# A change to a kernel

A Trainium2 kernel in raw Bass. Each change is traced through the code before it is run; then its result is given, and at the end why.

## The inputs

From the reference program:

~~~python
D_MODEL = 1024
BATCH = 1
SEQ = 512
DEPTH = 2
DEC_BATCH = 1
DEC_SEQ = 32
PAST_LEN = 1024
CHUNK = 64
HEAD_DIM = 64
H_RET = 4
H_GLA = 4
H_ATT = 8
W_RET = H_RET * HEAD_DIM
W_GLA = H_GLA * HEAD_DIM
W_ATT = H_ATT * HEAD_DIM
MIX_WIDTH = W_RET + W_GLA + W_ATT
GLA_RANK = 16
GLA_TAU = 16.0
BAND_CHUNKS = 8
ATT_REACH = BAND_CHUNKS * CHUNK
REL_MAX = 256
N_REL = CHUNK + REL_MAX
D_FF = 4 * D_MODEL
ROPE_BASE = 10000.0
EPS = 1e-6
IN_COLS = 4 * W_RET + 4 * W_GLA + GLA_RANK + 3 * W_ATT
kernel_name = 'hybrid_stream_encoder_step'
_drawn_inputs = setup_inputs
def setup_inputs(seed: int = 0) -> dict:
    key = jax.random.key(seed)
    ks = jax.random.split(key, 20)
    f32 = jnp.float32
    nrm = lambda k, shape, s: jax.random.normal(k, shape, f32) * s
    cache_rows = min(ATT_REACH, PAST_LEN)
    return {
        'x_prompt': nrm(ks[0], (BATCH, SEQ, D_MODEL), 1.0),
        'x_sample': nrm(ks[1], (DEC_BATCH, DEC_SEQ, D_MODEL), 1.0),
        'state_ret': nrm(ks[2], (DEPTH, DEC_BATCH, H_RET, HEAD_DIM, HEAD_DIM), 0.5),
        'state_gla': nrm(ks[3], (DEPTH, DEC_BATCH, H_GLA, HEAD_DIM, HEAD_DIM), 0.5),
        'cache_attn_k': nrm(ks[4], (DEPTH, DEC_BATCH, cache_rows, H_ATT, HEAD_DIM), 1.0),
        'cache_attn_v': nrm(ks[5], (DEPTH, DEC_BATCH, cache_rows, H_ATT, HEAD_DIM), 1.0),
        'norm1_w': 1.0 + nrm(ks[6], (DEPTH, D_MODEL), 0.02),
        'norm2_w': 1.0 + nrm(ks[7], (DEPTH, D_MODEL), 0.02),
        'final_norm_w': 1.0 + nrm(ks[8], (D_MODEL,), 0.02),
        'w_in': nrm(ks[9], (DEPTH, D_MODEL, IN_COLS), D_MODEL ** -0.5),
        'w_gla_a2': nrm(ks[10], (DEPTH, GLA_RANK, W_GLA), GLA_RANK ** -0.5),
        'b_gla_a': nrm(ks[11], (DEPTH, W_GLA), 0.1),
        'ret_gn_w': 1.0 + nrm(ks[12], (DEPTH, W_RET), 0.02),
        'gla_norm_w': 1.0 + nrm(ks[13], (DEPTH, W_GLA), 0.02),
        'rel_bias': nrm(ks[14], (DEPTH, H_ATT, N_REL), 0.1),
        'w_out': nrm(ks[15], (DEPTH, MIX_WIDTH, D_MODEL), MIX_WIDTH ** -0.5),
        'w_up': nrm(ks[16], (DEPTH, D_MODEL, D_FF), D_MODEL ** -0.5),
        'w_down': nrm(ks[17], (DEPTH, D_FF, D_MODEL), D_FF ** -0.5),
    }
def setup_inputs(seed=0):
    import zlib
    import numpy as np
    out = dict(_drawn_inputs(seed))
    spreads = {}
    factors = {'final_norm_w': 2.998, 'ret_gn_w': 7.366, 'gla_norm_w': 7.392, 'rel_bias': 5.682}
    for name, (base, spread) in spreads.items():
        noise = np.random.default_rng([zlib.crc32(name.encode()), seed]).standard_normal(out[name].shape)
        drawn = base * np.exp(spread * noise) if base else spread * noise
        out[name] = __import__('jax').numpy.asarray(drawn.astype(out[name].dtype))
    for name, factor in factors.items():
        out[name] = (out[name] * factor).astype(out[name].dtype)
    return out
~~~

## The kernel

This version passes the check below. Parts that the changes do not touch are left out, as marked.

~~~python
from contextlib import ExitStack
import numpy as np
import concourse.bass as bass
from concourse import mybir
P = 128
D = 1024
KC = D // P
TP, TS = 512, 32
T = TP + TS
HT = T // 2
L = 2
HD = 64
CH = 64
NC = TP // CH
NT = TP // P
# ... lines 16 to 19 left out
RAW, SPL = 4, 2
N_IN, N_OUT = 28, KC
# ... lines 22 to 32 left out
GK, GQ, GV, RK, RQ, RV, AQ, GATE = 0, 2, 4, 6, 8, 10, 12, 24
GLA, RET = 0, 1
# ... lines 35 to 86 left out
def hybrid_encoder(nc, x, wu, w_low, a2, small, wf, bias, bias_s, st_ret, st_gla, ck, cv,
# ... lines 88 to 90 left out
    with ctx:
# ... lines 92 to 99 left out
        raw = [sb(f"raw{i}", [P, D]) for i in range(RAW)]
# ... lines 101 to 103 left out
        xhi, xlo = sb("xhi", [P, KC, T], F32R), sb("xlo", [P, KC, T], F32R)
# ... lines 105 to 120 left out
        ym, yv, yl, yr, yn = (sb(n, [P, NT + 1]) for n in ("ym", "yv", "yl", "yr", "yn"))
# ... lines 122 to 129 left out
        F = [at(f"F{i}", [P, PW], zone + (4 + i) * Z) for i in range(2)]
# ... lines 131 to 141 left out
        S = at("S", [P, 2, NC + 1, HD], o + 14848)
        Ss = at("Ss", [P, 2, 2, HD], o + 19456)
# ... lines 144 to 150 left out
        vtk = [at(f"vtk{i}", [P, 5, P], o + 2560 * i) for i in range(2)]
        ktk = [at(f"ktk{i}", [P, 5, P], o + 5120 + 2560 * i) for i in range(2)]
# ... lines 153 to 161 left out
        PS = ctx.enter_context(nc.psum_tensor("PS", [P, 8, 512], F32))
        def halves(t):
            return t[:, :].rearrange("p (a b) -> p a b", a=2)
        sems = {}
        def sem(name):
# ... lines 167 to 178 stand in the diff
            "w_in0", "w_in1", "w_in2", "w_in3", "w_hi", "w_lo", "unit_done", "unit_read",
            "pe_low", "low_read", "pe_rms", "pe_z", "z_act", "z_min", "cum_ready",
            "r2_steps", "lev_x", "lev_f", "qk_pool", "qk_dve", "pe_lev", "lev_read",
            "pe_diag", "diag_read", "qe_act", "qe_dve", "kd_arg", "kd_act", "kd_ready", "dec_ready",
            "pe_tok", "tok_read", "pe_kv", "state_ready", "state_s_ready", "pe_out", "out_act", "out_dve",
            "pe_out_s", "outs_act", "outs_dve", "centred", "gn_var", "gn_act", "gn_done",
            "pe_back", "back_read", "rot_ready", "ret_scaled", "o_cleared", "s_cleared",
            "pe_heads", "heads_act", "heads_dve", "pe_score", "score_dve", "max_ready", "exp_done", "norm_done",
            "pe_score_s", "score_s_dve", "exp_s", "norm_s", "pe_turn", "turned", "pe_turn_s", "turned_s",
            "pe_pv", "pv_act", "pv_dve", "pe_pv_s", "pvs_act", "pvs_dve",
            "gate_act", "gate_dve", "cat_dve", "cat_hi", "cat_lo", "relu_ready", "z_hi", "z_lo", "out_dma", "stored0", "stored1", "dve_link", "act_link", "pool_link",
        ]
        for n in names:
            sem(n)
        layer_sems = [sems[n] for n in names]
        assert [s.num for s in layer_sems] == list(range(layer_sems[0].num, layer_sems[0].num + len(names)))
        def small_loads(sp, l, done):
            sp.dma_start(sm[:, :], small[l, :, :]).then_inc(done, 16)
            sp.dma_start(low_sb[:, :, 0:16], w_low[l, :, :, :]).then_inc(done, 16)
            sp.dma_start(a2_sb[:, :], a2[l, :, :]).then_inc(done, 16)
        nc.scalar.preload_act_table_set("natural_log_exp_and_others")
        xin = [at(f"xin{i}", [P, D], arena + 4096 * i) for i in range(5)]
        with nc.Block() as block:
            @block.sync
            def _(sp):
                for half, done in enumerate((x_in0, x_in1)):
                    c = slice(half * 512, (half + 1) * 512)
                    for i in range(NT):
                        sp.dma_start(xin[i][:, c], x[i * P:(i + 1) * P, c]).then_inc(done, 16)
                    sp.dma_start(xin[4][0:TS, c], x[TP:T, c]).then_inc(done, 16)
# ... lines 209 to 225 stand in the diff
                nc.gpsimd.memset(ones[:, :], 1.0).then_inc(const_set, 1)
                nc.gpsimd.memset(low_sb[:, :, :], 0.0).then_inc(const_set, 1)
                pool.wait_ge(const_set, 3)
# ... lines 229 to 231 left out
            def _(pe):
                pe.wait_ge(const_set, 4)
                pe.wait_ge(x_in0, 16 * (NT + 1))
                for kc in range(KC):
                    b = 2 * (kc % 4)
# ... lines 237 to 250 stand in the diff
                    nc.vector.tensor_copy(h[:, kc, TP:T], PS[:, b + 1, 0:TS]).then_inc(once_dve, 1)
                dve.wait_ge(first_split, 1)
                nc.vector.tensor_tensor(wlo[0][:, :], raw[0][:, :], f32(whi[0][:, :]), ALU.subtract) \
                    .then_inc(first_split, 1)
        with nc.Fori(0, L) as layer:
            with nc.Block() as block:
                @block.sync
                def _(sp):
                    def load(n, j):
                        if not (isinstance(n, int) and n == RAW):
                            sp.wait_ge(sems["w_lo"], n - RAW)
                        sp.dma_start(raw[j][:, :], wu[layer * UNITS + n, :, :]).then_inc(sems[f"w_in{j}"], 16)
                    def state_in(kind):
                        if kind == RET:
                            sp.wait_ge(sems["state_s_ready"], 2)
                            sp.wait_ge(sems["outs_dve"], 2)
                            sp.wait_ge(sems["out_dma"], 16 * 4)
                        src = (st_gla, st_ret)[kind]
                        for g in range(2):
                            sp.dma_start(Ss[:, g, 0, :], src[layer, g, :, :]).then_inc(sems["state_in"], 16)
                    def band_in(u):
                        if u == 0:
                            sp.wait_ge(sems["rot_ready"], 4)
                            sp.wait_ge(sems["pe_tok"], 4)
                        for p in range(2):
                            if u >= 1:
                                sp.wait_ge(sems["score_dve"], 4 * (2 * (u - 1) + p + 1))
                            sp.dma_start(Bh[p][:, :], bias[layer, 2 * u + p, :, :]).then_inc(sems[f"bias_in{p}"], 16)
                        if u >= 2:
                            sp.wait_ge(sems["pe_heads"], u - 1)
                            sp.wait_ge(sems["pe_pv_s"], u - 1)
                        cols = slice(u * P, (u + 1) * P)
                        for dst, src in ((ckb, ck), (cvb, cv)):
                            sp.dma_start(dst[u % 2][:, :, :], src[layer, :, cols].rearrange("(j p) c -> p j c", p=P)) \
                                .then_inc(sems[f"cache_in{u % 2}"], 16)
# ... lines 286 to 298 stand in the diff
                            load(i * RAW + j, j)
                    small_loads(sp, layer + 1, sems["small_in"])
                @block.gpsimd
                def _(pool):
# ... lines 303 to 308 left out
                    nc.gpsimd.memset(S[:, :, 0, :], 0.0).then_inc(sems["s_cleared"], 1)
# ... lines 310 to 332 left out
                    with pool.Fori(0, GROUPS) as g:
                        for m in range(KC):
                            pool.wait_ge(sems["unit_read"], g * N_MLP + (N_IN + N_OUT + KC + m + 1))
# ... lines 336 to 338 left out
                def _(act):
# ... lines 340 to 342 left out
                        ins.then_inc(sems["act_link"], 1)
                        act.wait_ge(sems["act_link"], links[0])
# ... lines 345 to 350 stand in the diff
                    def xhi_tile(kc, w):
                        nc.scalar.activation(xhi[:, kc, :], h[:, kc, :], ACT.Copy, scale=sm[:, w + kc:w + kc + 1]) \
                            .then_inc(sems["x_hi"], 1)
                    def squares(kc):
                        if kc >= 2:
                            act.wait_ge(sems["ss_ready"], kc - 1)
# ... lines 357 to 365 stand in the diff
                        if what == "rms":
                            act.wait_ge(sems["ms_ready"], 1)
                            link(nc.scalar.activation(nt[0][:, :], ssum[:, :], ACT.Ln))
                            nc.scalar.activation(nt[0][:, :], nt[0][:, :], ACT.Exp, scale=-0.5) \
                                .then_inc(sems["newton_act"], 1)
                        elif what == "z":
# ... lines 372 to 377 left out
                            link(nc.scalar.activation(f, f, ACT.Exp, scale=-1.0))
                            nc.scalar.activation(f, f, ACT.Ln, bias=1.0).then_inc(sems["z_act"], 1)
                        elif what == "cum":
# ... lines 381 to 383 left out
                            for g in range(2):
                                nc.scalar.activation(dec[:, g, 0:NC], gb[:, g * T + CH - 1:g * T + TP:CH], ACT.Exp,
                                                     scale=1.0 / 16)
                                ins = nc.scalar.activation(dec[:, g, NC:NC + 1], gb[:, (g + 1) * T - 1:(g + 1) * T],
                                                           ACT.Exp, scale=1.0 / 16)
# ... lines 389 to 394 left out
                        elif what == "tok":
                            _, kind, kv = st
                            n = TOK.index((kind, kv))
                            dst = (vtok, ktok)[kv == "k"]
# ... lines 399 to 404 left out
                        elif what == "out":
                            act.wait_ge(sems["pe_out"], st[1] + 1)
                            if st[1] == RET:
                                act.wait_ge(sems["back_read"], 2)
                            for p in range(2):
                                o_v = O[:, 0:16 * HD].rearrange("p (a b c) -> p a b c", b=2, c=HD)[:, :, p, :]
                                ins = nc.scalar.activation(o_v, PS[:, M0 + p, :].rearrange("p (a c) -> p a c", c=HD), ACT.Copy)
                            ins.then_inc(sems["out_act"], 1)
                            act.wait_ge(sems["out_dve"], 2 * (st[1] + 1))
                            if st[1] == RET:
                                act.wait_ge(sems["centred"], 1)
                            nc.scalar.activation(osq[:, 0:16 * HD], O[:, 0:16 * HD], ACT.Square).then_inc(sems["gn_act"], 1)
                        elif what == "out_s":
                            act.wait_ge(sems["o_cleared"], 1)
                            act.wait_ge(sems["pe_out_s"], st[1] + 1)
                            nc.scalar.activation(O[0:TS, 16 * HD:], PS[0:TS, M0, 0:256], ACT.Copy) \
                                .then_inc(sems["outs_act"], 1)
                            act.wait_ge(sems["outs_dve"], 2 * (st[1] + 1))
                            if st[1] == RET:
                                act.wait_ge(sems["centred"], 2)
                            nc.scalar.activation(osq[:, 16 * HD:], O[:, 16 * HD:], ACT.Square).then_inc(sems["gn_act"], 1)
                        elif what == "gn":
                            act.wait_ge(sems["gn_var"], st[1] + 1)
# ... lines 428 to 439 stand in the diff
                            for g in range(2):
                                j = 2 * (1 - kind) + g
                                nc.scalar.activation(oT[j][:, 0:TP], PS[:, M0 + g, :], ACT.Copy)
                                ins = nc.scalar.activation(oT[j][:, TP:T], PS[:, M0 + 2, g * TS:(g + 1) * TS], ACT.Copy)
                                ins.then_inc(sems["back_read"], 1)
                        elif what == "heads":
                            u = st[1]
                            act.wait_ge(sems["pe_heads"], u + 1)
                            if u >= 2:
                                act.wait_ge(sems["pe_pv_s"], u - 1)
                                act.wait_ge(sems[f"stored{u % 2}"], 64 * (u // 2))
# ... lines 451 to 453 left out
                            nc.scalar.activation(vtk[s][:, 0:NT, :], PS[:, M0, :].rearrange("p (i c) -> p i c", c=P), ACT.Copy)
                            nc.scalar.activation(vtk[s][0:TS, NT, :], PS[0:TS, M0 + 2, 0:P], ACT.Copy)
# ... lines 456 to 467 stand in the diff
                            for i in range(NT):
                                r = Pr[p][:, P_OFF[i]:P_OFF[i] + (i + 1) * P]
                                ins = nc.scalar.activation(r, r, ACT.Exp, bias=mx[:, p, i:i + 1], accum_out=rs[:, p, i:i + 1])
                            ins.then_inc(sems["exp_done"], 1)
                        elif what == "score_s":
                            act.wait_ge(sems["score_s_dve"], 2 * (st[1] + 1))
                            nc.scalar.activation(Prs[:, :], Prs[:, :], ACT.Exp, bias=mxs[:, 0:1], accum_out=rss[:, 0:1]) \
                                .then_inc(sems["exp_s"], 1)
                        elif what == "turn":
                            _, u, p = st
                            n = 2 * u + p
                            if n == 0:
                                act.wait_ge(sems["out_dma"], 16 * 8)
# ... lines 481 to 483 left out
                            for b in range(3):
                                c0, c1 = TURN_COLS[b]
                                nc.scalar.activation(PT[p][:, c0:c1], PS[:, M0 + b, 0:c1 - c0], ACT.Copy) \
                                    .then_inc(sems["turned"], 1)
                        elif what == "turn_s":
                            u = st[1]
                            act.wait_ge(sems["pe_turn_s"], u + 1)
                            nc.scalar.activation(PTs[:, 0:NT, :], PS[:, M0 + 3, 0:256].rearrange("p (j c) -> p j c", c=64), ACT.Copy)
                            nc.scalar.activation(PTs[0:TS, NT, :], PS[0:TS, M0 + 3, 256:320], ACT.Copy) \
                                .then_inc(sems["turned_s"], 1)
                        elif what == "pv":
                            u = st[1]
                            act.wait_ge(sems["pe_pv"], u + 1)
                            nc.scalar.activation(zhi[:, 4 + u, 0:TP], PS[:, M0 + 0, :], ACT.Copy).then_inc(sems["pv_act"], 1)
                        elif what == "pv_s":
                            u = st[1]
                            act.wait_ge(sems["pe_pv_s"], u + 1)
                            nc.scalar.activation(zhi[:, 4 + u, TP:T], PS[:, M0 + 3, 0:TS], ACT.Copy).then_inc(sems["pvs_act"], 1)
# ... lines 502 to 510 left out
                    def late_f(which):
                        if which == 0:
                            nc.scalar.activation(qe_g[:, :], gb[:, :], ACT.Exp, scale=1.0 / 16).then_inc(sems["qe_act"], 1)
                        else:
                            act.wait_ge(sems["kd_arg"], 1)
                            nc.scalar.activation(F[0][:, :], F[0][:, :], ACT.Exp, scale=1.0 / 16).then_inc(sems["kd_act"], 1)
                    def new_x(m):
                        act.wait_ge(sems["unit_read"], N_IN + m + 1)
# ... lines 519 to 521 left out
                        nc.scalar.activation(sq[m % 2][:, :], h[:, m, :], ACT.Square).then_inc(sems["squared"], 1)
                    def relu(k, g):
# ... lines 524 to 531 left out
                        nc.scalar.activation(zhi[:, k, :], r[:, :], ACT.Copy).then_inc(sems["z_hi"], 1)
# ... lines 533 to 540 left out
                    def gate_exp(j):
                        act.wait_ge(sems["gate_dve"], 2 * j + 1)
                        nc.scalar.activation(sq[j % 2][:, :], sq[j % 2][:, :], ACT.Exp).then_inc(sems["gate_act"], 1)
                    def gate_out(j):
                        act.wait_ge(sems["cat_dve"], j + 1)
                        nc.scalar.activation(zhi[:, j, :], G[j][:, :], ACT.Copy).then_inc(sems["cat_hi"], 1)
# ... lines 547 to 575 left out
                    for j in range(1, RAW):
                        act.wait_ge(sems[f"w_in{j}"], 16 * (UNITS // RAW))
                    act.wait_ge(sems["out_dma"], 16 * 8)
                    for s in range(2):
                        act.wait_ge(sems[f"stored{s}"], 64 * 2)
                @block.vector
                def _(dve):
# ... lines 583 to 587 left out
                    def rest(n, g=0):
                        dve.wait_ge(sems["w_hi"], g * N_MLP + n)
                        nc.vector.tensor_tensor(wlo[n % SPL][:, :], raw[n % RAW][:, :], f32(whi[n % SPL][:, :]),
                                                ALU.subtract).then_inc(sems["w_lo"], 1)
                    def xlo_tile(kc, w, count):
                        dve.wait_ge(sems["x_hi"], count)
                        nc.vector.scalar_tensor_tensor(xlo[:, kc, :], h[:, kc, :], sm[:, w + kc:w + kc + 1],
                                                       f32(xhi[:, kc, :]), ALU.mult, ALU.subtract) \
                            .then_inc(sems["x_lo"], 1)
# ... lines 597 to 601 left out
                    def add_square(kc):
                        dve.wait_ge(sems["squared"], kc + 1)
                        if kc == 0:
                            nc.vector.tensor_copy(ssum[:, :], sq[0][:, :]).then_inc(sems["ss_ready"], 1)
                        else:
                            dve.wait_ge(sems["ss_ready"], kc)
                            nc.vector.tensor_tensor(ssum[:, :], ssum[:, :], sq[kc % 2][:, :], ALU.add) \
# ... lines 609 to 617 stand in the diff
                    def unit_out(n):
                        src = PS[:, bank(n):bank(n) + 2, 0:HT]
                        dve.wait_ge(sems["unit_done"], n + 1)
                        if n == 0:
                            dve.wait_ge(sems["rstd_ready"], 1)
                        if n == RQ:
                            dve.wait_ge(sems["rot_ready"], 2)
                        def out(dst, by):
                            return nc.vector.tensor_tensor(dst, src, by, ALU.mult)
                        if n in (GQ, GQ + 1):
                            d = gq[:, (n - GQ) * T:(n - GQ + 1) * T].rearrange("p (a b) -> p a b", a=2)
                            ins = nc.vector.scalar_tensor_tensor(d, src, HD ** -0.5, halves(rstd), ALU.mult, ALU.mult)
                        elif n in (RK, RQ):
                            if n == RK:
                                link(nc.vector.tensor_tensor(nt[0][:, :], cos_sb[:, :], rstd[:, :], ALU.mult))
                                link(nc.vector.tensor_tensor(nt[1][:, :], sin_sb[:, :], rstd[:, :], ALU.mult))
                            link(out(halves(rot[0]), halves(nt[0])))
                            ins = out(halves(rot[1]), halves(nt[1]))
                        elif n in (RK + 1, RQ + 1):
                            link(out(halves(sq[0]), halves(nt[1])))
                            ins = out(halves(sq[1]), halves(nt[0]))
                        elif n >= GATE:
                            ins = out(halves(G[n - GATE]), halves(rstd))
                        elif n >= AQ:
                            u, which = divmod(n - AQ, 3)
                            d = halves(qkv[u % 2][which])
                            if which == 0:
                                ins = nc.vector.scalar_tensor_tensor(d, src, HD ** -0.5, halves(rstd), ALU.mult, ALU.mult)
                            else:
                                ins = out(d, halves(rstd))
                        else:
                            d, first = {0: (gk, GK), 1: (gk, GK), 4: (gv, GV), 5: (gv, GV), 10: (rv, RV), 11: (rv, RV)}[n]
                            ins = out(d[:, (n - first) * T:(n - first + 1) * T].rearrange("p (a b) -> p a b", a=2),
                                      halves(rstd))
                        ins.then_inc(sems["unit_read"], 1)
                    def rotary(first, g):
                        dst = rk if first == RK else rq
# ... lines 655 to 689 left out
                    def stage(st):
                        what = st[0]
                        if what == "rms":
# ... lines 693 to 695 left out
                            rest(2)
# ... lines 697 to 704 left out
                            unit_out(0)
                            unit_out(1)
                        elif what == "z":
                            g = st[1]
                            dve.wait_ge(sems["pe_z"], g + 1)
                            nc.vector.tensor_scalar(gb[:, g * T:(g + 1) * T].rearrange("p (a b) -> p a b", a=2),
# ... lines 711 to 716 stand in the diff
                            for g in range(2):
                                c = slice(g * T, (g + 1) * T)
                                nc.vector.tensor_tensor_scan(gb[:, c], reset_sb[:, :], gb[:, c], 0.0, ALU.mult, ALU.add) \
# ... lines 720 to 723 left out
                        elif what == "diag":
                            kind = st[1]
                            if kind == GLA:
# ... lines 727 to 738 left out
                            if kind == RET:
# ... lines 740 to 781 left out
                        elif what == "kv":
# ... lines 783 to 786 left out
                            if kind == RET:
                                dve.wait_ge(sems["pe_out"], 1)
# ... lines 789 to 801 stand in the diff
                                nc.vector.scalar_tensor_tensor(Ss[:, g, 1, :], Ss[:, g, 0, :], by,
                                                               PS[:, M0 + 2, g * HD:(g + 1) * HD], ALU.mult, ALU.add) \
                                    .then_inc(sems["state_s_ready"], 1)
                        elif what == "out":
# ... lines 806 to 810 left out
                            if st[1] == RET:
                                dve.wait_ge(sems["out_dve"], 4)
                                centre(0, 16)
                        elif what == "out_s":
# ... lines 815 to 820 left out
                            if kind == RET:
# ... lines 822 to 842 left out
                        elif what == "score":
# ... lines 844 to 849 left out
                            for i, b, c in SCORE:
                                w = (i + 1) * P
                                nc.vector.tensor_tensor_reduce(
                                    out=Pr[p][:, P_OFF[i]:P_OFF[i] + w], in0=PS[:, M0 + b, c:c + w], in1=Bh[p][:, TP - w:TP],
                                    scale=1.0, scalar=-3e38, op0=ALU.add, op1=ALU.max, accum_out=mx[:, p, i:i + 1]) \
# ... lines 855 to 906 left out
                        nc.vector.tensor_tensor(zlo[:, j, :], G[j][:, :], f32(zhi[:, j, :]), ALU.subtract) \
                            .then_inc(sems["cat_lo"], 1)
# ... lines 909 to 917 stand in the diff
                        if half == 0 and n > GATE + 1:
                            gate_rest(n - GATE - 2)
                        if half == 1 and n > GATE:
                            gate_min(n - GATE - 1)
                            gate_mul(n - GATE - 1)
                    def residual(m):
                        n = N_IN + m
                        dve.wait_ge(sems["unit_done"], n + 1)
                        hv = h[:, m, :].rearrange("p (a b) -> p a b", a=2)
                        nc.vector.tensor_tensor(hv, PS[:, 2 * (n % 2):2 * (n % 2) + 2, 0:HT], hv, ALU.add) \
# ... lines 928 to 936 stand in the diff
                            gate_mul(3)
                            gate_rest(3)
# ... lines 939 to 941 left out
                    def square(k, g):
                        n = N_IN + N_OUT + k
# ... lines 944 to 950 left out
                    def scaled(m, g):
                        n = N_IN + N_OUT + KC + m
# ... lines 953 to 956 left out
                    with dve.Fori(0, GROUPS) as g:
                        for k in range(N_MLP):
                            rest(N_IN + N_OUT + k + 1, g)
# ... lines 960 to 974 left out
                def _(pe):
# ... lines 976 to 987 left out
                            pe.wait_ge(sems["w_lo"], g * N_MLP + n)
# ... lines 989 to 992 left out
                    def products(n, src, kcs, first=True, last=True, parts=(0, 1), ready=None):
                        (hi, lo), b, s = src, bank(n), n % SPL
                        for a in parts:
                            c, o = slice(a * HT, (a + 1) * HT), PS[:, b + a, 0:HT]
                            for kc in kcs:
                                if ready is not None and a == 0:
                                    ready(kc)
                                w = slice(kc * P, (kc + 1) * P)
                                mm(o, whi[s][:, w], hi[:, kc, c], first and kc == kcs[0], False)
                                mm(o, whi[s][:, w], lo[:, kc, c], False, False)
                                ins = mm(o, wlo[s][:, w], hi[:, kc, c], False, last and kc == kcs[-1])
                        if last and parts[-1] == 1:
                            ins.then_inc(sems["unit_done"], 1)
# ... lines 1006 to 1010 left out
                    def stage(st, quarter=0):
# ... lines 1012 to 1036 left out
                        elif what == "diag":
                            kind = st[1]
                            q, k = ((gq, gk), (rq, rk))[kind]
                            pe.wait_ge(sems["unit_read"], GQ + 2) if kind == GLA else pe.wait_ge(sems["rot_ready"], 4)
# ... lines 1041 to 1074 left out
                        elif what == "tok":
                            _, kind, kv = st
                            src = ((gv, rv), (F[0], rk))[kv == "k"][kind]
# ... lines 1078 to 1111 left out
                        elif what == "out":
# ... lines 1113 to 1116 left out
                            pe.wait_ge(sems["state_ready"], 2 * NC * (kind + 1))
                            pe.wait_ge(sems["qe_dve"], 1) if kind == GLA else pe.wait_ge(sems["ret_scaled"], 2)
# ... lines 1119 to 1129 left out
                        elif what == "out_s":
# ... lines 1131 to 1138 left out
                            pe.wait_ge(sems["state_in"], 32 * (kind + 1))
# ... lines 1140 to 1223 left out
                        elif what == "pv":
# ... lines 1225 to 1227 left out
                            pe.wait_ge(sems["heads_act"], u + 1)
                            for j in range(NT):
                                for p in range(2):
                                    r = slice(64 * p, 64 * p + 64)
                                    last = mm(PS[r, M0, j * P:TP], vtk[u % 2][:, j, r],
# ... lines 1233 to 1235 left out
                        elif what == "pv_s":
# ... lines 1237 to 1239 left out
                            for j in range(NT):
                                for p in range(2):
                                    r = slice(64 * p, 64 * p + 64)
                                    mm(PS[r, M0 + 3, 0:TS], cvb[u % 2][:, j, r], PTs[:, j, TS * p:TS * p + TS], j == 0, False)
                            for p in range(2):
                                r = slice(64 * p, 64 * p + 64)
                                last = mm(PS[r, M0 + 3, 0:TS], vtk[u % 2][0:TS, NT, r], PTs[0:TS, NT, TS * p:TS * p + TS],
                                          False, True)
# ... lines 1248 to 1258 stand in the diff
                            stage(st)
                        if half == 0:
                            begin(n)
                        products(n, (xhi, xlo), all_kc[:4], parts=(half,), last=False)
                        for st in PE_STEPS.get((n, half), []):
                            if st[0] == "level":
                                stage(st, 1)
                        products(n, (xhi, xlo), all_kc[4:], parts=(half,), first=False)
# ... lines 1267 to 1272 left out
                    begin(N_IN)
                    products(N_IN, (zhi, zlo), first, last=False, ready=cat_ready)
                    stage(("pv_s", 3))
                    begin(N_IN + 1)
                    products(N_IN + 1, (zhi, zlo), first, last=False)
                    products(N_IN, (zhi, zlo), later, first=False, ready=cat_ready)
                    products(N_IN + 1, (zhi, zlo), later, first=False)
                    for m in range(2, KC):
                        begin(N_IN + m)
                        products(N_IN + m, (zhi, zlo), all_kc)
                    early, late = all_kc[:-1], all_kc[-1:]
                    pe.wait_ge(sems["x_lo"], 2 * KC - 1)
                    with pe.Fori(0, GROUPS) as g:
                        for k in range(N_MLP):
                            n, src = N_IN + N_OUT + k, (xhi, xlo) if k < KC else (zhi, zlo)
                            def ready(kc):
                                if k == KC:
                                    pe.wait_ge(sems["z_lo"], g * KC + (kc + 1))
                                elif kc == KC - 1:
                                    pe.wait_ge(sems["x_lo"], 2 * KC)
# ... lines 1293 to 1296 left out
        ysq = at("ysq", [P, D], arena)
        yt = [at(f"yt{i}", [P, D], arena + 4096 * (1 + i)) for i in range(NT + 1)]
        wf_sb = at("wf_sb", [P, D], arena + 4096 * (NT + 2))
        with nc.Block() as block:
            def rows(i):
                return P if i < NT else TS
            def banks(i):
                return 2 * (i % 4)
            @block.sync
            def _(sp):
                sp.dma_start(wf_sb[:, :], wf).then_inc(wf_in, 16)
                for i in range(NT + 1):
                    sp.wait_ge(y_ready, 2 * (i + 1))
                    dst = y_p[i * P:(i + 1) * P, :] if i < NT else y_s
                    sp.dma_start(dst, yt[i][0:rows(i), :]).then_inc(once_out, 16)
                sp.wait_ge(once_out, 16 * (NT + 1))
            @block.tensor
            def _(pe):
                for i in range(NT + 1):
                    if i >= 4:
                        pe.wait_ge(y_ready, 2 * (i - 3))
                    for kc in range(KC):
                        b, o = banks(i) + kc // 4, (kc % 4) * P
                        last = nc.tensor.transpose(PS[0:rows(i), b, o:o + P], h[:, kc, i * P:i * P + rows(i)], ident[:, :])
# ... lines 1321 to 1338 stand in the diff
                def link(ins):
                    steps[0] += 1
                    ins.then_inc(y_link, 1)
# ... lines 1342 to 1355 stand in the diff
                    link(nc.vector.tensor_tensor(yn[0:r, c], yn[0:r, c], yr[0:r, c], ALU.mult))
                    for a in range(2):
                        o = slice(a * 512, (a + 1) * 512)
                        nc.vector.scalar_tensor_tensor(yt[i][0:r, o], PS[0:r, banks(i) + a, :], yn[0:r, c], wf_sb[0:r, o],
                                                       ALU.mult, ALU.mult).then_inc(y_ready, 1)
def weight_units(w_in, w_out, w_up, w_down):
    qa, ka, va, ga, qb, kb, vb, gb, _low, qc, kc, vc = (0, 256, 512, 768, 1024, 1280, 1536, 1792, 2048, 2064, 2576, 3088)
# ... lines 1363 to 1365 left out
    for l in range(L):
        cols = []
        for base in (kb, qb, vb):
            cols += [base + g * P + np.arange(P) for g in range(2)]
        for base in (ka, qa):
            for x in range(2):
                cols.append(np.concatenate([base + hd * HD + x * 32 + np.arange(32) for hd in range(4)]))
        cols += [va + g * P + np.arange(P) for g in range(2)]
        for u in range(4):
            cols += [base + u * P + np.arange(P) for base in (qc, kc, vc)]
        for base in (ga, gb):
            cols += [base + g * P + np.arange(P) for g in range(2)]
        out += [unit(w_in[l][:, c]) for c in cols]
# ... lines 1379 to 1388 left out
def tables():
    f = np.float32
    pos = np.concatenate([np.arange(TP), PAST + np.arange(TS)]).astype(f)
    half = HD // 2
# ... lines 1393 to 1420 left out
def kernel(x_prompt, x_sample, state_ret, state_gla, cache_attn_k, cache_attn_v, norm1_w, norm2_w, final_norm_w,
# ... lines 1422 to 1443 left out
    named = dict(
        x=np.concatenate([x_prompt.reshape(TP, D), x_sample.reshape(TS, D)]),
        wu=weight_units(w_in, w_out, w_up, w_down),
# ... lines 1447 to 1466 left out
~~~

## The check

Each version is built for the chip and then run in the instruction-level simulator with its race detector on. The run must end, and the outputs must be finite and agree with the reference within bounds. A version can fail by a data race, a semaphore race, a deadlock, NaN or inf, wrong values, a read of memory that it has not written, or a refusal by the build. The simulator fills memory that was never written with NaN and refuses most reads of bytes that still belong to an earlier tile.

## Change 1, to the kernel above

~~~diff
--- before.py
+++ after.py
@@ -167,12 +167,13 @@
             if name not in sems:
                 sems[name] = ctx.enter_context(nc.semaphore(name))
             return sems[name]
-        once_in, once_dve, once_pe, once_act, once_out = (
-            sem(n) for n in ("once_in", "once_dve", "once_pe", "once_act", "once_out"))
+        tables_in, small0_in, once_dve, once_pe, once_act, once_out = (
+            sem(n) for n in ("tables_in", "small0_in", "once_dve", "once_pe", "once_act", "once_out"))
+        first_raw = {n: sem(f"first_raw{n}") for n in range(1, RAW)}
         const_set, x_in0, x_in1, raw_in, first_split = (
             sem(n) for n in ("const_set", "x_in0", "x_in1", "raw_in", "first_split"))
-        wf_in, y_turned, y_mean, y_log, y_link, y_ready = (
-            sem(n) for n in ("wf_in", "y_turned", "y_mean", "y_log", "y_link", "y_ready"))
+        wf_in, y_turned, y_squares, y_mean, y_log, y_guess, y_link, y_ready = (
+            sem(n) for n in ("wf_in", "y_turned", "y_squares", "y_mean", "y_log", "y_guess", "y_link", "y_ready"))
         names = [
             "small_in", "state_in", "bias_in0", "bias_in1", "cache_in0", "cache_in1", "bias_s_in",
             "x_hi", "x_lo", "squared", "sq_used", "ss_ready", "ms_ready", "low_scaled", "ss_all", "newton_act", "rstd_ready",
@@ -209,17 +210,23 @@
                     if half == 0:
                         sp.dma_start(raw[0][:, :], wu[0, :, :]).then_inc(raw_in, 16)
                 sp.wait_ge(const_set, 3)
-                small_loads(sp, 0, once_in)
-                for n in range(1, RAW):
-                    sp.dma_start(raw[n][:, :], wu[n, :, :]).then_inc(once_in, 16)
+                small_loads(sp, 0, small0_in)
+                sp.dma_start(raw[1][:, :], wu[1, :, :]).then_inc(first_raw[1], 16)
                 for dst, src in ((cos_sb, cos_t), (sin_sb, sin_t), (reset_sb, reset), (lm_sb, lmask),
                                  (dm_sb, dmask), (qd_sb, qdec), (kd_sb, kdec), (sd_sb, sdec)):
-                    sp.dma_start(dst[:], src).then_inc(once_in, 16)
-                sp.wait_ge(once_in, 16 * (3 + RAW - 1 + 8))
+                    sp.dma_start(dst[:], src).then_inc(tables_in, 16)
+                for n in range(2, RAW):
+                    sp.dma_start(raw[n][:, :], wu[n, :, :]).then_inc(first_raw[n], 16)
+                sp.wait_ge(small0_in, 16 * 3)
             @block.scalar
             def _(act):
                 act.wait_ge(raw_in, 16)
                 nc.scalar.activation(whi[0][:, :], raw[0][:, :], ACT.Copy).then_inc(first_split, 1)
+                for kc in range(1, KC, 2):
+                    b = 2 * (kc % 4)
+                    act.wait_ge(once_pe, kc + 1)
+                    nc.scalar.activation(h[:, kc, 0:TP], PS[:, b, :], ACT.Copy).then_inc(once_act, 1)
+                    nc.scalar.activation(h[:, kc, TP:T], PS[:, b + 1, 0:TS], ACT.Copy).then_inc(once_act, 1)
             @block.gpsimd
             def _(pool):
                 nc.gpsimd.memset(ident[:, :], 0.0).then_inc(const_set, 1)
@@ -237,14 +244,14 @@
                     if kc == KC // 2:
                         pe.wait_ge(x_in1, 16 * (NT + 1))
                     if kc >= 4:
-                        pe.wait_ge(once_dve, 2 * (kc - 3))
+                        pe.wait_ge((once_dve, once_act)[kc % 2], 2 * ((kc - 4) // 2 + 1))
                     for i in range(NT):
                         nc.tensor.transpose(PS[:, b, i * P:(i + 1) * P], xin[i][:, kc * P:(kc + 1) * P], ident[:, :])
                     nc.tensor.transpose(PS[:, b + 1, 0:TS], xin[4][0:TS, kc * P:(kc + 1) * P],
                                         ident[0:TS, 0:TS]).then_inc(once_pe, 1)
             @block.vector
             def _(dve):
-                for kc in range(KC):
+                for kc in range(0, KC, 2):
                     b = 2 * (kc % 4)
                     dve.wait_ge(once_pe, kc + 1)
                     nc.vector.tensor_copy(h[:, kc, 0:TP], PS[:, b, :]).then_inc(once_dve, 1)
@@ -286,13 +293,29 @@
                         if u >= 1:
                             sp.wait_ge(sems["score_s_dve"], 2 * u)
                         sp.dma_start(Bs[:, :], bias_s[layer, u, :, :]).then_inc(sems["bias_s_in"], 16)
+                    def states_out(kind):
+                        sp.wait_ge(sems["state_ready"], 16 * (kind + 1))
+                        sp.wait_ge(sems["state_s_ready"], 2 * (kind + 1))
+                        dst, dst_s = ((gla_p, gla_s), (ret_p, ret_s))[kind]
+                        for g in range(2):
+                            sp.dma_start(dst[layer, g, :, :], S[:, g, NC, :]).then_inc(sems["out_dma"], 16)
+                            sp.dma_start(dst_s[layer, g, :, :], Ss[:, g, 1, :]).then_inc(sems["out_dma"], 16)
+                    def rows_out(u):
+                        sp.wait_ge(sems["heads_act"], u + 1)
+                        s, cols = u % 2, slice(u * P, (u + 1) * P)
+                        for dst, dst_s, src in ((k_p, k_s, ktk[s]), (v_p, v_s, vtk[s])):
+                            sp.dma_start(dst[layer, :, cols].rearrange("(i p) c -> p i c", p=P), src[:, 0:NT, :]) \
+                                .then_inc(sems[f"stored{s}"], 16)
+                            sp.dma_start(dst_s[layer, :, cols], src[0:TS, NT, :]).then_inc(sems[f"stored{s}"], 16)
                     load(RAW, 0)
                     state_in(GLA)
-                    between = {12: lambda: state_in(RET), 15: lambda: band_in(0), 18: lambda: band_in(1),
-                               21: lambda: band_in(2), 24: lambda: band_in(3)}
+                    between = {11: (states_out, GLA), 12: (state_in, RET), 14: (states_out, RET), 15: (band_in, 0),
+                               17: (rows_out, 0), 18: (band_in, 1), 20: (rows_out, 1), 21: (band_in, 2),
+                               23: (rows_out, 2), 24: (band_in, 3), 26: (rows_out, 3)}
                     for n in range(RAW + 1, N_IN + RAW):
                         if n - RAW in between:
-                            between[n - RAW]()
+                            step, arg = between[n - RAW]
+                            step(arg)
                         load(n, n % RAW)
                     with sp.Fori(N_IN // RAW + 1, UNITS // RAW + 1) as i:
                         for j in range(RAW):
@@ -345,6 +368,8 @@
                     def split(n, g=0):
                         if n >= RAW:
                             act.wait_ge(sems[f"w_in{n % RAW}"], g * (16 * N_MLP // RAW) + 16 * (n // RAW))
+                        else:
+                            act.wait_ge(first_raw[n], 16)
                         if n >= SPL:
                             act.wait_ge(sems["unit_done"], g * N_MLP + (n - SPL + 1))
                         nc.scalar.activation(whi[n % SPL][:, :], raw[n % RAW][:, :], ACT.Copy).then_inc(sems["w_hi"], 1)
@@ -357,9 +382,11 @@
                         nc.scalar.activation(sq[kc % 2][:, :], h[:, kc, :], ACT.Square).then_inc(sems["squared"], 1)
                     for kc in range(KC):
                         xhi_tile(kc, 0)
-                        if kc == 0:
+                        if kc == 1:
                             split(1)
-                        squares(kc)
+                            squares(0)
+                        if kc >= 1:
+                            squares(kc)
                     split(2)
                     def stage(st):
                         what = st[0]
@@ -428,12 +455,6 @@
                             link(nc.scalar.activation(gst[1][:, :], gst[0][:, :], ACT.Ln))
                             nc.scalar.activation(gst[1][:, :], gst[1][:, :], ACT.Exp, scale=-0.5) \
                                 .then_inc(sems["gn_act"], 1)
-                            act.wait_ge(sems["state_ready"], 16 * (st[1] + 1))
-                            act.wait_ge(sems["state_s_ready"], 2 * (st[1] + 1))
-                            dst, dst_s = ((gla_p, gla_s), (ret_p, ret_s))[st[1]]
-                            for g in range(2):
-                                act.dma_start(dst[layer, g, :, :], S[:, g, NC, :]).then_inc(sems["out_dma"], 16)
-                                act.dma_start(dst_s[layer, g, :, :], Ss[:, g, 1, :]).then_inc(sems["out_dma"], 16)
                         elif what == "back":
                             kind = st[1]
                             act.wait_ge(sems["pe_back"], kind + 1)
@@ -456,12 +477,6 @@
                             nc.scalar.activation(ktk[s][0:TS, NT, :], PS[0:TS, M0 + 2, P:2 * P], ACT.Copy)
                             nc.scalar.activation(ktk[s][:, 0:NT, :], PS[:, M0 + 1, :].rearrange("p (i c) -> p i c", c=P),
                                                  ACT.Copy).then_inc(sems["heads_act"], 1)
-                            act.wait_ge(sems["heads_act"], u + 1)
-                            cols = slice(u * P, (u + 1) * P)
-                            for dst, dst_s, src in ((k_p, k_s, ktk[s]), (v_p, v_s, vtk[s])):
-                                act.dma_start(dst[layer, :, cols].rearrange("(i p) c -> p i c", p=P), src[:, 0:NT, :]) \
-                                    .then_inc(sems[f"stored{s}"], 16)
-                                act.dma_start(dst_s[layer, :, cols], src[0:TS, NT, :]).then_inc(sems[f"stored{s}"], 16)
                         elif what == "score":
                             _, u, p = st
                             act.wait_ge(sems["max_ready"], 2 * u + p + 1)
@@ -609,9 +624,11 @@
                                 .then_inc(sems["ss_ready"], 1)
                     for kc in range(KC):
                         xlo_tile(kc, 0, kc + 1)
-                        if kc == 0:
+                        if kc == 1:
                             rest(1)
-                        add_square(kc)
+                            add_square(0)
+                        if kc >= 1:
+                            add_square(kc)
                     nc.vector.tensor_tensor(low_sb[:, :, :], low_sb[:, :, :],
                                             sm[:, 0:KC].unsqueeze(2).to_broadcast([P, KC, 32]), ALU.mult) \
                         .then_inc(sems["low_scaled"], 1)
@@ -711,6 +728,7 @@
                                                     PS[:, M0 + 2 * g:M0 + 2 * g + 2, 0:HT], sm[:, 16 + g:17 + g], 0.0,
                                                     ALU.add, ALU.min).then_inc(sems["z_min"], 1)
                         elif what == "cum":
+                            dve.wait_ge(tables_in, 16 * 8)
                             dve.wait_ge(sems["z_min"], 2)
                             dve.wait_ge(sems["z_act"], 4)
                             link(nc.vector.tensor_tensor(gb[:, :], gb[:, :], F[0][:, :], ALU.subtract))
@@ -789,13 +807,13 @@
                                 dve.wait_ge(sems["out_dma"], 16 * 4)
                             for c in range(NC):
                                 for g in range(2):
+                                    if c:
+                                        dve.wait_ge(sems["state_ready"], 2 * NC * kind + 2 * c - 1 + g)
                                     by = dec[:, g, c:c + 1] if kind == GLA else sd_sb[:, g, 0:1]
                                     o = (2 * (c // 2) + g) * HD
                                     nc.vector.scalar_tensor_tensor(S[:, g, c + 1, :], S[:, g, c, :], by,
                                                                    PS[:, M0 + c % 2, o:o + HD], ALU.mult, ALU.add) \
                                         .then_inc(sems["state_ready"], 1)
-                                if c + 1 < NC:
-                                    dve.wait_ge(sems["state_ready"], 2 * NC * kind + 2 * (c + 1))
                             dve.wait_ge(sems["state_in"], 32 * (kind + 1))
                             for g in range(2):
                                 by = dec[:, g, NC:NC + 1] if kind == GLA else sd_sb[:, g, 1:2]
@@ -909,9 +927,11 @@
                     for n, half in SLOTS:
                         if half == 0 and n >= 3:
                             unit_out(n - 1)
+                        if half == 0 and n < 16:
+                            rest(n + 1)
                         for st in DVE_STEPS.get((n, half), []):
                             stage(st)
-                        if half == 0:
+                        if half == 0 and n >= 16:
                             rest(n + 1)
                         if (n, half) in ROTARY:
                             rotary(*ROTARY[(n, half)])
@@ -928,9 +948,10 @@
                             .then_inc(sems["unit_read"], 1)
                         xlo_tile(m, KC, KC + m + 1)
                     for m in range(KC):
+                        if m == 0:
+                            unit_out(N_IN - 1)
                         rest(N_IN + m + 1)
                         if m == 0:
-                            unit_out(N_IN - 1)
                             gate_rest(2)
                             gate_min(3)
                             stage(("pv_s", 3))
@@ -1248,11 +1269,15 @@
                             last.then_inc(sems["pe_pv_s"], 1)
                             give((3,), "pvs_dve", u + 1)
                     begin(0)
+                    for kc in range(2):
+                        pe.wait_ge(sems["x_lo"], kc + 1)
+                        products(0, (xhi, xlo), (kc,), kc == 0, False)
                     begin(1)
-                    for kc in range(KC):
+                    products(1, (xhi, xlo), (0, 1), last=False)
+                    for kc in range(2, KC):
                         pe.wait_ge(sems["x_lo"], kc + 1)
                         for n in range(2):
-                            products(n, (xhi, xlo), (kc,), kc == 0, kc == KC - 1)
+                            products(n, (xhi, xlo), (kc,), False, kc == KC - 1)
                     all_kc = tuple(range(KC))
                     for n, half in SLOTS:
                         for st in PE_STEPS.get((n, half), []):
@@ -1321,18 +1346,22 @@
                     last.then_inc(y_turned, 1)
             @block.scalar
             def _(act):
-                for i in range(NT + 1):
+                def squares(i):
                     r = rows(i)
                     act.wait_ge(y_turned, i + 1)
                     if i >= 1:
-                        act.wait_ge(once_act, 2 * i)
-                    src = PS[0:r, banks(i):banks(i) + 2, :]
-                    nc.scalar.activation(ysq[0:r, :].rearrange("p (a b) -> p a b", a=2), src, ACT.Square,
-                                         accum_out=ym[0:r, i:i + 1]).then_inc(once_act, 1)
+                        act.wait_ge(y_squares, i)
+                    nc.scalar.activation(ysq[0:r, :].rearrange("p (a b) -> p a b", a=2), PS[0:r, banks(i):banks(i) + 2, :],
+                                         ACT.Square, accum_out=ym[0:r, i:i + 1]).then_inc(y_squares, 1)
+                squares(0)
+                for i in range(NT + 1):
+                    r = rows(i)
+                    if i < NT:
+                        squares(i + 1)
                     act.wait_ge(y_mean, i + 1)
                     nc.scalar.activation(yl[0:r, i:i + 1], yv[0:r, i:i + 1], ACT.Ln).then_inc(y_log, 1)
                     act.wait_ge(y_log, i + 1)
-                    nc.scalar.activation(yr[0:r, i:i + 1], yl[0:r, i:i + 1], ACT.Exp, scale=-0.5).then_inc(once_act, 1)
+                    nc.scalar.activation(yr[0:r, i:i + 1], yl[0:r, i:i + 1], ACT.Exp, scale=-0.5).then_inc(y_guess, 1)
             @block.vector
             def _(dve):
                 steps = [0]
@@ -1342,14 +1371,16 @@
                     dve.wait_ge(y_link, steps[0])
                 def mean(i):
                     r, c = rows(i), slice(i, i + 1)
-                    dve.wait_ge(once_act, 2 * i + 1)
+                    dve.wait_ge(y_squares, i + 1)
                     nc.vector.tensor_scalar(yv[0:r, c], ym[0:r, c], 1.0 / D, EPS, ALU.mult, ALU.add).then_inc(y_mean, 1)
                 dve.wait_ge(wf_in, 16)
+                mean(0)
                 for i in range(NT + 1):
                     r, c = rows(i), slice(i, i + 1)
-                    mean(i)
+                    if i < NT:
+                        mean(i + 1)
                     dve.wait_ge(y_mean, i + 1)
-                    dve.wait_ge(once_act, 2 * i + 2)
+                    dve.wait_ge(y_guess, i + 1)
                     link(nc.vector.tensor_tensor(yn[0:r, c], yr[0:r, c], yr[0:r, c], ALU.mult))
                     link(nc.vector.tensor_tensor(yn[0:r, c], yn[0:r, c], yv[0:r, c], ALU.mult))
                     link(nc.vector.tensor_scalar(yn[0:r, c], yn[0:r, c], -0.5, 1.5, ALU.mult, ALU.add))
~~~

### Trace

1. Hunks in order.
- Semaphores: `once_in` becomes `tables_in`, `small0_in` and `first_raw[1..3]`; `y_squares` and `y_guess` are added.
- First block: SP loads are split by semaphore, and the exit waits only for `small0_in`. ACT now copies odd kc from PSUM to `h`, and DVE copies even kc. The PE waits follow.
- SP layer stream: `states_out` and `rows_out` move here from ACT, and `between` is re-slotted.
- ACT: `split` waits for `first_raw`; the order in the first kc loop changes; the state and row DMAs are removed.
- DVE: the same kc reorder; a `tables_in` wait in "cum"; finer waits in "kv"; `rest(n + 1)` goes before the stages for n < 16; `unit_out(27)` goes before `rest(29)`.
- PE: units 0 and 1 are reordered for kc 0 and 1.
- Last block: squares and means run one tile ahead.

2. First transposes. Banks are `b = 2 * (kc % 4)`: kc 0..3 use 0/1, 2/3, 4/5, 6/7.
- At kc=4 PE waits `once_dve` 2, which is the two copies of kc=0. At kc=5 it waits `once_act` 2 (kc=1). At kc=6 it waits dve 4 (kc=0, 2). At kc=7 it waits act 4 (kc=1, 3).
- ACT stays on banks 2, 3, 6, 7 and DVE on 0, 1, 4, 5, so no bank is shared while a copy runs.
- ACT first waits `raw_in` 16, a load that waits for nothing in the PE. No cycle follows.

3. Loads still in flight after the first block. Who waits for each?
- sm, low_sb and a2_sb: `sp.wait_ge(small0_in, 16 * 3)`, three DMAs at 16 each.
- raw[1..3]: `act.wait_ge(first_raw[n], 16)` in `split`, one DMA per semaphore. `rest(n)` waits `w_hi`, behind that split. The reload of raw[1] as unit 5 waits `w_lo` 1. In layer 1 the wait holds at once, but raw was then loaded through `w_in`, whose totals ACT awaits at the layer's end.
- Tables: eight DMAs, `dve.wait_ge(tables_in, 16 * 8)` = 128. The reset scan stands behind it in the same stage. cos and sin are read in `unit_out(RK)`, n=6, at slot 7, so "cum" must come sooner. The step table is left out. The decay masks serve level, diag and RET work, which follows the cumulative gate or rotary work. Pool reads are left out too. The full count of one semaphore is awaited, as the Trainium skill's page "DMA: Bandwidth & Descriptors" requires.

4. First kc loop.
- ACT issues xhi 0, xhi 1, split(1), squares 0 and 1, then xhi 2. squares(2) waits `ss_ready` 1.
- DVE issues xlo 0 (x_hi 1), xlo 1 (x_hi 2), rest(1) (w_hi 1), add_square 0 and 1. add_square(0) needs only squared 1, so `ss_ready` 1 arrives. At kc=7, squares(7) waits `ss_ready` 6, given by add_square(5). Each wait is met by earlier work.

5. PE start.
- Unit 0 takes kc=0 with first=True and kc=1 with first=False, neither last. After `begin(1)`, unit 1 takes (0, 1) with the start flag only where `kc == kcs[0]`.
- kc 2..7 use first=False, and kc=7 closes unit 0 and then unit 1.
- Each part has its own bank, so no start flag clears another group's bits. `unit_done` reaches 1 and 2 in order. `x_lo` 2 is awaited before unit 1 reads kc 0 and 1.

6. "kv" waits. For c=1, g=0 the wait is `2*1 - 1 + 0` = 1, the write of S[0, 1]; g=1 waits 2. At c=4, g=1 it is 8, after eight writes. At c=7, g=1 it is 14, the write of S[1, 7]. RET adds 16. Each equals the operation that wrote its input, so the read is covered.

7. Moved stores.
- `states_out(GLA)` at 11 waits 16 and 2, then posts four DMAs, 64. `state_in(RET)` at 12 waits `out_dma` 64 and RET "kv" waits 64. `states_out(RET)` at 14 makes 128, the count for "turn" 0 and for the layer's end.
- Could SP stall the weights? `load(15)` now stands behind GLA "kv"; before, `load(16)` stood behind the later GLA norm. `load(18)` stands behind RET "kv"; the old order put pe_tok 4 before `load(19)`. The slots are left out, but units 4..11 feed this work, so loads through 17 look ample.
- `rows_out(u)` at 17, 20, 23, 26 waits `heads_act` u+1, with loads done through 20, 23, 26 and 29. Head group 0 needs units 12..14 and group 3 needs 21..23. Each call posts 64 on `stored{s}`; heads(2) waits 64 and the end waits 128. `heads_act` rides on the last ACT copy, whose queue is strict FIFO.

8. `rest(n + 1)` before the stages for n < 16.
- For n >= 3, `unit_out(n - 1)` has already waited `unit_done` n, which is what split(n+1) needs from PE. What remains is ACT: if its loop ran a same-slot stage fed by a DVE stage before that split, both would stop. That loop is left out.
- At n=2, rest(3) comes first, while rest(2) sits inside stage "rms". Were "rms" a step of (2, 0), rest(3) would precede rest(2), and PE could pass `w_lo` 2 with wlo[0] stale, or DVE would hang on w_hi 3. If "rms" is called ahead of the loop, nothing changes. The table is unprinted, so this stays open.
- The cut at 16 looks like a bound chosen against the slot table, which leans toward n=2 being harmless.

9. `unit_out(27)` before `rest(29)`: the former waits `unit_done` 28 and split(29) also needs 28. Either order works.

10. Last block.
- ACT: squares 0, squares 1, then Ln and Exp of tile 0. DVE: mean 0, mean 1, tile 0. mean(1) waits y_squares 2, issued before ACT's wait on `y_mean` 1, which mean(0) gives.
- At i=3, squares(4) waits `y_turned` 5; PE tile 4 waits `y_ready` 2, from DVE tile 0, long finished. No squares(5) is asked for.
- ACT can read banks(i+2) or banks(i+3) while DVE reads banks(i), and these differ. DVE's read of banks(i) waits `y_guess` i+1, after squares(i). ysq rewrites wait `y_squares`.

11. Weighing. No printed line yields a certain fault. The riskiest reorder is rest(3) against rest(2), open on the unseen step table; after it comes the table read outside DVE. The riskiest new access that does close is the raw read in `split`, by `act.wait_ge(first_raw[n], 16)`. The forecast is a pass, with a hang at the early slots as the main alternative.

Verdict before the run: it passes the check (chance of passing: 66 in 100).

### Result

The version failed with a data race.

~~~text
RaceCondition: Single-core race (core 0)
WRITE(raw2_51) without proper synchronization with prior op READ(raw2_51) which is DVE instruction #30, but this WRITE is only synchronized with DVE instructions through #28. The current op is SDMA packets on HWDGE queue of SP (qSPDynamicHW) engines 0,1,2,3,4,5,6,7,8,9,10,11,12,13,14,15 (#29 on engine 0).
Prior Instruction I-1509 : DVE TensorTensor wait:S[w_hi]>=2 out=[dt.float32r@wlo0_55_set:[[1024, 128], [1, 1024]]] in=[dt.float32@raw2_51_set:[[1024, 128], [1, 1024]], dt.float32@whi0_53_set:[[1024, 128], [1, 1024]]] op=AluOpType.subtract  update:S[w_lo]++1
Current Instruction I-345 :  SP DMACopy out=[dt.float32@raw2_51_set:[[1024, 128], [1, 1024]], R64[SP_bcreg0_lo:SP_bcreg0_hi]] in=[dt.float32@in_wu_set:R[SP_tmp_343][[1024, 128], [1, 1024]], R64[SP_bcreg0_lo:SP_bcreg0_hi]] queue=qSPDynamicHW mode=Copy oob_is_err=True cce_op=AluOpType.bypass single_packet=False ant_dge_precooked=True  update:S[w_in2]+=16
~~~

## Trying a fix

Step 8 named this risk. DVE #30, waiting `w_hi` 2, is `rest(2)`; #28 is likely `rest(3)`, now first at n=2 and raising `w_lo` to 2. `load(6, 2)` waits `n - RAW` = 2, so raw2 is overwritten before #30 finishes reading. `rest(2)`, likely in the (2, 0) stage, must precede `rest(3)`.

~~~diff
--- before.py
+++ after.py
@@ -928,9 +928,9 @@
                         if half == 0 and n >= 3:
                             unit_out(n - 1)
-                        if half == 0 and n < 16:
+                        if half == 0 and 2 < n < 16:
                             rest(n + 1)
                         for st in DVE_STEPS.get((n, half), []):
                             stage(st)
-                        if half == 0 and n >= 16:
+                        if half == 0 and not 2 < n < 16:
                             rest(n + 1)
                         if (n, half) in ROTARY:
~~~

With n=2 back behind its stages, `w_lo` 2 comes from `rest(2)` and 3 from `rest(3)`, so the raw reloads and the PE waits count the right reads again. The two conditions are complements, so each unit is still split once. From n=3 the early order stays; a cycle with the unprinted ACT loop, or a table read outside DVE, could have been hidden by this early failure. A pass is more likely than either. Chance of passing: 80 in 100.

The patched version passed the check.

The run confirms that the order at n=2 was the fault; the patch moves `rest(3)` only across the stages of (2, 0), so the pass also implies that "rms", which holds `rest(2)`, is one of them, though the table itself is left out. The patched version was not run on a chip. It cures the fault and gives up only the early `rest(3)`. Two wordings need correcting. "Step 8 named this risk": it named the inverted order, not the reload of `raw[2]`. "is overwritten": the wait merely permits that.

## Why change 1 failed

The rule comes from the code: a wait on a count names a unit only if the units increment in order. `load` and the PE both read `w_lo` that way. Before the change the stages ran first, which kept the order.

A chip could be harmed too: the Trainium skill's page "Trainium Architecture — The Big Picture" calls unsynchronised concurrent access to the same memory a real hazard. The PE's wait of `w_lo` n for unit 2 could also pass with `wlo[0]` still old (not run).

The trace in hindsight. Step 8 found the inverted order and then let it go: "The cut at 16 looks like a bound chosen against the slot table, which leans toward n=2 being harmless." An author's choice of bound is not evidence.

The printed code pointed the other way. The `for n, half in SLOTS` loop follows directly on the last helper, "rms" is a branch of the `stage` that loop calls, it holds `rest(2)`, `unit_out(0)` and `unit_out(1)`, and the loop's own `unit_out(n - 1)` begins at n=3. That makes a step at (2, 0) the likely place.

Step 8 also named only the stale `wlo[0]` and a hang. It did not follow `w_lo` to its other waiter, SP. Step 3 had tested only `raw[1]`: "The reload of raw[1] as unit 5 waits `w_lo` 1". The same sum for unit 6 gives `w_lo` 2, and in the inverted order `rest(3)` supplies that count before `rest(2)` has read `raw[2]`. Step 11 then chose a pass with that order unresolved.

To carry over. When a change moves an instruction that increments a shared counting semaphore past code that may hold another such increment, list the increments in their new order and recheck every waiter, buffer reloads included.
